# A change to a kernel

A Trainium2 kernel in raw Bass. Each change is traced through the code before it is run; then its result is given, and at the end why.

## The inputs

From the reference program:

~~~python
D_MODEL = 1024
BATCH = 1
SEQ = 1024
DEPTH = 1
HEAD_DIM = 64
ATTN_HEADS = 8
ATTN_KV_HEADS = 2
ATTN_GROUP = ATTN_HEADS // ATTN_KV_HEADS
WINDOW = 128
ATTN_WIDTH = ATTN_HEADS * HEAD_DIM
ATTN_KV_WIDTH = ATTN_KV_HEADS * HEAD_DIM
RET_HEADS = 4
RET_HEAD_DIM = 128
RET_WIDTH = RET_HEADS * RET_HEAD_DIM
RET_CHUNK = 128
PEER_HEADS = 8
PEER_N_KEYS = 128
PEER_N_EXPERTS = PEER_N_KEYS * PEER_N_KEYS
PEER_QUERY_DIM = 256
PEER_HALF_DIM = PEER_QUERY_DIM // 2
PEER_TOPK = 16
PEER_BLOCK = 128
DEEPNORM_ALPHA = (2 * DEPTH) ** 0.25
DEEPNORM_BETA = (8 * DEPTH) ** -0.25
LN_EPS = 1e-5
GN_EPS = 1e-5
IN_SPLITS = (ATTN_WIDTH, ATTN_KV_WIDTH, ATTN_KV_WIDTH, RET_WIDTH, RET_WIDTH, RET_WIDTH, RET_WIDTH, D_MODEL, D_MODEL)
IN_WIDTH = sum(IN_SPLITS)
V_COLUMN_GROUPS = (2, 5)
kernel_name = "hybrid_swa_retention_peer_deepnorm"
_drawn_inputs = setup_inputs
def setup_inputs(seed: int = 0) -> dict:
    key = jax.random.key(seed)
    ks = jax.random.split(key, 16)
    f32 = jnp.float32
    def normal(k, shape, scale):
        return jax.random.normal(k, shape, f32) * scale
    col_scale = np.concatenate([np.full((w,), DEEPNORM_BETA if i in V_COLUMN_GROUPS else 1.0, np.float32)
                                for i, w in enumerate(IN_SPLITS)])
    return {
        "x": normal(ks[0], (BATCH, SEQ, D_MODEL), 1.0),
        "w_in": normal(ks[1], (DEPTH, D_MODEL, IN_WIDTH), D_MODEL ** -0.5) * jnp.asarray(col_scale),
        "attn_sinks": normal(ks[2], (DEPTH, ATTN_HEADS), 0.5),
        "ret_gn_gain": 1.0 + normal(ks[3], (DEPTH, RET_WIDTH), 0.02),
        "w_attn_branch": normal(ks[4], (DEPTH, ATTN_WIDTH, D_MODEL), DEEPNORM_BETA * ATTN_WIDTH ** -0.5),
        "w_ret_branch": normal(ks[5], (DEPTH, RET_WIDTH, D_MODEL), DEEPNORM_BETA * RET_WIDTH ** -0.5),
        "w_out": normal(ks[6], (DEPTH, D_MODEL, D_MODEL), DEEPNORM_BETA * D_MODEL ** -0.5),
        "ln_mix_gain": 1.0 + normal(ks[7], (DEPTH, D_MODEL), 0.02),
        "ln_mix_bias": normal(ks[8], (DEPTH, D_MODEL), 0.02),
        "w_peer_query": normal(ks[9], (DEPTH, D_MODEL, PEER_HEADS * PEER_QUERY_DIM), D_MODEL ** -0.5),
        "peer_sub_keys": normal(ks[10], (DEPTH, 2, PEER_N_KEYS, PEER_HALF_DIM), PEER_HALF_DIM ** -0.5),
        "peer_down": normal(ks[11], (DEPTH, PEER_N_EXPERTS, D_MODEL), D_MODEL ** -0.5),
        "peer_up": normal(ks[12], (DEPTH, PEER_N_EXPERTS, D_MODEL), DEEPNORM_BETA),
        "ln_ffn_gain": 1.0 + normal(ks[13], (DEPTH, D_MODEL), 0.02),
        "ln_ffn_bias": normal(ks[14], (DEPTH, D_MODEL), 0.02),
    }
def setup_inputs(seed=0):
    import zlib
    import numpy as np
    out = dict(_drawn_inputs(seed))
    spreads = {}
    factors = {'attn_sinks': 4.683, 'ret_gn_gain': 5.16, 'ln_ffn_gain': 2.741, 'ln_ffn_bias': 2.873}
    for name, (base, spread) in spreads.items():
        noise = np.random.default_rng([zlib.crc32(name.encode()), seed]).standard_normal(out[name].shape)
        drawn = base * np.exp(spread * noise) if base else spread * noise
        out[name] = __import__('jax').numpy.asarray(drawn.astype(out[name].dtype))
    for name, factor in factors.items():
        out[name] = (out[name] * factor).astype(out[name].dtype)
    return out
~~~

## The kernel

This version passes the check below. Parts that the changes do not touch are left out, as marked.

~~~python
from contextlib import ExitStack
import concourse.bass as bass
import numpy as np
from concourse import mybir
F32 = mybir.dt.float32
U32 = mybir.dt.uint32
ALU = mybir.AluOpType
ACT = mybir.ActivationFunctionType
AX = mybir.AxisListType.X
P = 128
D = 1024
KD = D // P
S = 1024
TILES = 2
NT = TILES * P
BLOCKS = S // NT
HD, KVH, GROUP = 64, 2, 4
AH = KVH * GROUP
RH = 4
PH, TOPK, NK = 8, 16, 128
SLOTS = PH * TOPK
ALPHA = float(2.0 ** 0.25)
EPS = 1e-5
FAR = 1.0e30
LOWEST = -3.0e38
RING = 10
PAIR = 2
GROUPS = TILES * SLOTS // PAIR
TGROUPS = SLOTS // PAIR
_ROUNDS = -(-GROUPS // (RING // PAIR))
_SHORT = _ROUNDS * (RING // PAIR) - GROUPS
PLACE = [j for r in range(_ROUNDS) for j in range(RING // PAIR - ((r + 1) * _SHORT // _ROUNDS > r * _SHORT // _ROUNDS))]
WRING = 3
BANKS = 6
PARTS = (
    [("kv",), ("qa", 0), ("qa", 1), ("scores", 0, 0), ("qr", 0), ("turn", 0, 0), ("scores", 0, 1),
     ("qr", 1), ("pv", 0, 0), ("turn", 0, 1), ("scores", 1, 0), ("kr", 0), ("pv", 0, 1), ("turn", 1, 0),
     ("scores", 1, 1), ("kr", 1), ("pv", 1, 0), ("turn", 1, 1), ("vr", 0), ("pv", 1, 1), ("vr", 1),
# ... lines 39 to 41 left out
       for p in ([("gate", m), ("gate", m + 1)] if m else []) + [("branch", m), ("branch", m + 1)]]
    + [("out", n) for n in range(4)] + [("norm", 0), ("x1turn", 0), ("norm", 1), ("x1turn", 1)]
    + [p for h in range(PH) for p in (("query", h), ("halves", h))]
    + [("pick", 0, s) for s in range(6)] + [("publish",)]
)
TAIL = tuple(("pick", 1, s) for s in range(6))
PAIRS = [p for p in PARTS if p[0] in ("kv", "qa", "qr", "kr", "vr", "gr", "gate", "out", "query")
         or (p[0] == "branch" and p[1] % 2 == 0)]
PAIR_AT = {p: n for n, p in enumerate(PAIRS)}
for _m in range(1, KD, 2):
    PAIR_AT[("branch", _m)] = PAIR_AT[("branch", _m - 1)]
USES = []
for _p in PARTS:
    _n = {"scores": 2, "turn": 2, "ret_scores": 2, "ret_out": 2, "x1turn": 2, "norm": 0, "pick": 0, "publish": 0}
    USES += [(*_p, i) for i in range(_n.get(_p[0], 1))]
USE_AT = {u: n for n, u in enumerate(USES)}
LAST_USE = [USE_AT[(p[0], p[1] + 1, 0) if p[0] == "branch" else (*p, 0)] for p in PAIRS]
BANK_USES = [len(range(b, len(USES), BANKS)) for b in range(BANKS)]
BUF_PAIRS = [len(range(b, len(PAIRS), WRING)) for b in range(WRING)]
C_IDENT, C_DIST, C_RMASK, C_QDEC, C_KDEC, C_IOTA, C_END = np.cumsum([0, P, 2 * P, RH * P, RH * P, RH, TOPK]).tolist()
R_MG, R_MB, R_FG, R_FB, R_GN, R_SINK, R_END = np.cumsum([0, D, D, D, D, RH * P, AH]).tolist()
def log_gammas():
    return np.log1p(-(2.0 ** (-5.0 - np.arange(RH, dtype=np.float32)))).astype(np.float32)
# ... lines 65 to 70 left out
    pos = np.arange(P, dtype=np.float32)
# ... lines 72 to 78 left out
def build(nc, xT_d, xn_d, w_d, keys_d, const_d, par_d, rows_d, out_d):
    slopes = [float(2.0 ** (-8.0 * (h + 1) / AH)) for h in range(AH)]
    chunk_decay = [float(np.exp(np.float32(P) * g)) for g in log_gammas()]
    with ExitStack() as ctx:
        def sb(name, shape, dt=F32):
            return ctx.enter_context(nc.sbuf_tensor(name, shape, dt))
        def sem(name):
            return ctx.enter_context(nc.semaphore(name))
        ps = ctx.enter_context(nc.psum_tensor("ps", [P, 8, 512], F32))
        acc = ps[:, BANKS:8, :].rearrange("p a b -> p (a b)")
        const = sb("const", [P, C_END])
# ... lines 90 to 94 left out
        iota = const[:, C_IOTA:C_END]
        par = sb("par", [P, R_END])
        keys = sb("keys", [P, 2, NK])
        weights = sb("weights", [P, WRING, 2, KD, P])
        rows = sb("rows", [P, RING, 2, D])
# ... lines 100 to 105 left out
        vr = sb("vr", [P, TILES, RH * P])
        gates = sb("gates", [P, 2, 2, NT])
        pick8k = sb("pick8k", [P, 2, D])
        probs = pick8k[:, 0, :].rearrange("p (j s) -> p j s", j=GROUP)
        probsT = pick8k[:, 1, :].rearrange("p (k n) -> p k n", k=2)
        cand = pick8k[:, :, :].rearrange("p a b -> p (a b)").rearrange("p (h c) -> p h c", h=PH)
        attnT = sb("attnT", [P, GROUP, NT])
        retT = pick8k[:, 1, :].rearrange("p (h n) -> p h n", h=RH)
        maskedT = sb("maskedT", [P, RH * P])
# ... lines 115 to 118 left out
        merged = sb("merged", [P, KD, NT])
        qT = merged[:, 0:GROUP, :]
        swish = merged[:, GROUP:, :].rearrange("p a b -> p (a b)").rearrange("p (t n) -> p t n", t=TILES)
        onehot = merged[:, :, :].rearrange("p a b -> p (a b)").rearrange("p (s a) -> p s a", a=TOPK)
        queryT = attnT[:, 0:2, :]
        small = sb("small", [P, 32])
        stats = sb("stats", [P, RH, 6])
# ... lines 126 to 129 left out
        rest = vr[:, 0, :].rearrange("p (a c) -> p a c", a=2)
        val = maskedT[:, :].rearrange("p (t a h k) -> p t a h k", t=TILES, a=2, h=PH)
        idx = kd[:, :].bitcast(U32).rearrange("p (t a h k) -> p t a h k", t=TILES, a=2, h=PH)
        idxf, posf = (qd[:, 2 * i:2 * i + 2, :] for i in range(2))
        part_e = ret[:, 0:2 * SLOTS].rearrange("p (a s) -> p a s", a=2)
        posu = ret[:, 2 * SLOTS:].bitcast(U32).rearrange("p (a s) -> p a s", a=2)
        topv = sb("topv", [P, PH, TOPK])
        topp = sb("topp", [P, SLOTS], U32)
# ... lines 138 to 141 left out
        gate = sb("gate", [P, TILES, SLOTS])
# ... lines 143 to 147 left out
        fstats = sb("fstats", [P, 2, 6])
        fmv = sb("fmv", [P, 2])
        frstd = sb("frstd", [P, 1])
        const_landed = sem("const_landed")
        landed = [sem(f"weights_landed{b}") for b in range(WRING)]
        xT_landed, xn_landed = sem("xT_landed"), sem("xn_landed")
        bank_full = sem("bank_full")
        emptied = [sem(f"bank_emptied{b}") for b in range(BANKS)]
        state_zeroed = sem("state_zeroed")
        max_ready, exp_done, probs_ready = sem("max_ready"), sem("exp_done"), sem("probs_ready")
        qd_ready, ret_ready, x1_ready = sem("qd_ready"), sem("ret_ready"), sem("x1_ready")
        gdiff_ready, gexp_done = sem("gdiff_ready"), sem("gate_exp_done")
        swish_exp = sem("swish_exp")
        mix_step, fin_step = sem("mix_step"), sem("fin_step")
# ... lines 162 to 168 left out
        def at(b, per, n):
            return b * per + n
        def started(b):
            return not isinstance(b, int) or b > 0
        def filled(b, *use):
            return at(b, len(USES), USE_AT[use] + 1)
        def bank_no(*use):
            return USE_AT[use] % BANKS
        def bank_of(*use):
            return ps[:, bank_no(*use), :]
        def free(b, *use):
            return at(b, BANK_USES[bank_no(*use)], USE_AT[use] // BANKS + 1)
        def stands(b, *uses):
            last = {bank_no(*u): u for u in sorted(uses, key=USE_AT.get)}
            return [(emptied[n], free(b, *u) + 1) for n, u in last.items()]
        def buffer(g, i):
            return PLACE[g] * PAIR + i
        def arrived(b, g):
            return at(b, 16 * PLACE.count(PLACE[g]), 16 * PLACE[:g + 1].count(PLACE[g]))
        def used_before(b, g):
            n = max([m for m in range(g) if PLACE[m] == PLACE[g]], default=None)
            if n is None:
                return at(b, GROUPS, max(m for m in range(GROUPS) if PLACE[m] == PLACE[g]) + 1 - GROUPS) if started(b) else None
            return at(b, GROUPS, n + 1)
        def settle(eng):
            eng.sem_inc(passed[eng is pool_engine], 1)
        def spread(g, mix, done):
            goal = min(len(PARTS), max(0, g - len(TAIL) + 1) * len(PARTS) // (GROUPS - len(TAIL) - 4))
            while done[0] < goal:
                next(mix)
                done[0] += 1
        block = ctx.enter_context(nc.Block())
        @block.sync
        def _(sp):
            sp.dma_start(const[:, :], const_d).then_inc(const_landed, 16)
            def loads(b):
                if started(b):
                    sp.wait_ge(bank_full, at(b, len(USES), 0))
                sp.dma_start(xT[:, :, :], xT_d[bass.ds(b, 1)].rearrange("b p k n -> (b p) k n")).then_inc(xT_landed, 16)
                for n, pair in enumerate(PAIRS):
                    if n >= WRING:
                        sp.wait_ge(bank_full, at(b, len(USES), LAST_USE[n - WRING] + 1))
                    elif started(b):
                        last = max(m for m in range(len(PAIRS)) if m % WRING == n)
                        sp.wait_ge(bank_full, at(b - 1, len(USES), LAST_USE[last] + 1))
                    sp.dma_start(weights[:, n % WRING].rearrange("p u k c -> p (u k c)"),
                                 w_d[n]).then_inc(landed[n % WRING], 16)
                    if isinstance(b, int) and n == 0:
                        sp.dma_start(par[:, :], par_d).then_inc(const_landed, 16)
                        sp.dma_start(keys[:, :, :], keys_d).then_inc(const_landed, 16)
                    if pair == ("gate", 5):
                        sp.wait_ge(bank_full, filled(b, "ret_turn", 1, 0))
                        sp.dma_start(x1n[:, :, :],
                                     xn_d[bass.ds(b, 1)].rearrange("b p t d -> (b p) t d")).then_inc(xn_landed, 16)
            loads(0)
            with sp.Fori(1, BLOCKS) as b:
                loads(b)
        @block.gpsimd
        def _(pool):
            def gathers(b):
                for g in range(GROUPS):
                    t, s0 = g // TGROUPS, (g % TGROUPS) * PAIR
                    if g % TGROUPS == 0:
                        pool.wait_ge(published, at(b, TILES, t + 1))
                    if used_before(b, g) is not None:
                        pool.wait_ge(up_done, used_before(b, g))
                        settle(pool)
                    for i in range(PAIR):
                        buf = buffer(g, i)
                        pool.indirect_dma_start(
                            out=rows[:, buf].rearrange("p a d -> p (a d)"), out_offset=None, in_=rows_d,
                            in_offset=bass.IndirectOffsetOnAxis(ap=expert[:, t, s0 + i:s0 + i + 1], axis=0),
                        ).then_inc(gathered[buf], 16)
            gathers(0)
            with pool.Fori(1, BLOCKS) as b:
                gathers(b)
        @block.scalar
        def _(act):
            def copy(out, use, b, scale=1.0, part=None):
                act.wait_ge(bank_full, filled(b, *use))
                bank = bank_of(*use)
                act.activation(out, bank if part is None else bank[part], ACT.Copy, scale=scale).then_inc(emptied[bank_no(*use)], 1)
            def mixer(b, parts=PARTS):
                for part in parts:
# ... lines 253 to 283 left out
                    elif kind in ("gr", "gate"):
# ... lines 285 to 290 left out
                        elif started(b):
                            for bank_emptied, turn in stands(b - 1, ("branch", KD - 2 + n, 0)):
                                act.wait_ge(bank_emptied, turn)
                        ins = act.activation(gates[:, n % 2].rearrange("p a n -> p (a n)"), bank, ACT.Exp, scale=-1.0)
                        if kind == "gate":
                            ins.then_inc(emptied[bank_no(*part, 0)], 1)
                        else:
                            ins.then_inc(swish_exp, 1)
                    elif kind == "ret_turn":
                        c = pos[0]
                        act.wait_ge(bank_full, filled(b, *part, 0))
                        bank = bank_of(*part, 0)
                        act.activation(retT[:, :, c * P:c * P + P],
                                             bank.rearrange("p (h n) -> p h n", h=RH), ACT.Copy).then_inc(emptied[bank_no(*part, 0)], 1)
                    elif kind == "x1turn":
                        t = pos[0]
                        for i in range(2):
                            act.wait_ge(bank_full, filled(b, *part, i))
                            bank = bank_of(*part, i)
                            act.activation(xT[:, 4 * i:4 * i + 4, t * P:t * P + P],
                                                 bank.rearrange("p (k n) -> p k n", k=4), ACT.Copy).then_inc(emptied[bank_no(*part, i)], 1)
                    elif kind == "query":
                        copy(queryT[:, :, :].rearrange("p a n -> p (a n)"), (*part, 0), b)
                    elif kind == "pick" and pos[1] == 5:
                        t = pos[0]
                        act.wait_ge(gdiff_ready, at(b, TILES, t + 1))
                        act.activation(topv[:, :, :], topv[:, :, :], ACT.Exp).then_inc(gexp_done, 1)
                    yield
            def peer(b, mix):
                done = [0]
                tail = mixer(b, TAIL)
                for g in range(GROUPS):
                    act.wait_ge(dots_done, at(b, GROUPS, g + 1))
                    if g > 1:
                        act.wait_ge(diag_ready, at(b, GROUPS, g - 1))
                    act.activation(hact[:, g % 2, :], hdot[:, g % 2, :], ACT.Gelu).then_inc(gelu_done, 1)
                    if g < len(TAIL):
                        next(tail)
                    if mix:
                        spread(g, mix, done)
# ... lines 331 to 333 left out
            def store(b, t):
                act.wait_ge(out_ready, at(b, TILES, t + 1))
                act.dma_start(out_d[bass.ds(b, 1), t].rearrange("b p d -> (b p) d"), y[:, :]).then_inc(stored, 16)
            act.sem_inc(stored, 16)
            act.wait_ge(const_landed, 48)
            for _ in mixer(0):
                pass
            with act.Fori(0, BLOCKS - 1) as b:
                peer(b, mixer(b + 1))
            peer(BLOCKS - 1, None)
            act.wait_ge(stored, 16 * (TILES * BLOCKS + 1))
        @block.tensor
        def _(pe):
            def mixer(b, parts=PARTS):
                for part in parts:
                    kind, *pos = part
                    if part in PAIR_AT:
                        n = PAIR_AT[part]
                        if kind != "branch" or pos[0] % 2 == 0:
                            pe.wait_ge(landed[n % WRING], at(b, 16 * BUF_PAIRS[n % WRING], 16 * (n // WRING + 1)))
                        w = weights[:, n % WRING]
                    if part == ("kv",):
                        pe.wait_ge(xT_landed, at(b, 16, 16))
                    last = None
                    if kind in ("qa", "qr", "kr", "gate", "query", "kv", "vr", "gr"):
                        if part == ("query", 0):
                            for bank_emptied, turn in stands(b, *(("x1turn", t, i) for t in range(TILES) for i in range(2))):
# ... lines 361 to 503 left out
            def up(b, g):
                t, s0 = g // TGROUPS, (g % TGROUPS) * PAIR
                if g == TGROUPS:
                    pe.wait_ge(acc_read, at(b, TILES, 1))
                pe.wait_ge(diag_ready, at(b, GROUPS, g + 1))
                for i in range(PAIR):
                    buf = buffer(g, i)
                    for n in range(2):
                        last = pe.matmul(acc[:, n * 512:n * 512 + 512], diag[:, g % 2, i, :],
                                         rows[:, buf, 1, n * 512:n * 512 + 512],
                                         start=s0 + i == 0, stop=s0 + i == SLOTS - 1, skip_group_check=True)
                last.then_inc(up_done, 1)
            def peer(b, mix):
                done = [0]
                for g in range(GROUPS):
                    if mix:
                        spread(g, mix, done)
                    if g:
                        up(b, g - 1)
                up(b, GROUPS - 1)
            pe.wait_ge(const_landed, 48)
            for _ in mixer(0):
                pass
            with pe.Fori(0, BLOCKS - 1) as b:
# ... lines 528 to 530 left out
        def _(dve):
            def mixer(b, parts=PARTS):
                chain = 0 if parts is PARTS else MIX_STEPS
                def count():
                    nonlocal chain
                    chain += 1
                    return at(b, MIX_STEPS + TAIL_STEPS, chain)
                def top16(vals, ids, src, scratch):
                    dve.max(vals[:, 0:8], src).then_inc(mix_step, 1)
                    dve.wait_ge(mix_step, count())
                    settle(dve)
                    dve.max_index(ids[:, 0:8], vals[:, 0:8], src)
                    dve.match_replace(scratch, vals[:, 0:8], src, LOWEST).then_inc(mix_step, 1)
                    dve.wait_ge(mix_step, count())
                    settle(dve)
                    dve.max(vals[:, 8:16], scratch).then_inc(mix_step, 1)
                    dve.wait_ge(mix_step, count())
                    settle(dve)
                    return dve.max_index(ids[:, 8:16], vals[:, 8:16], scratch)
                for part in parts:
                    kind, *pos = part
                    first = isinstance(b, int) and b == 0
                    if kind == "kv":
                        dve.wait_ge(bank_full, filled(b, *part, 0))
                        bank = bank_of(*part, 0)
                        dve.tensor_copy(kT[:, 0, :], kT[:, 2, :])
# ... lines 557 to 560 left out
                    elif kind == "scores":
                        c, h = pos
                        lo = P if first and c == 0 else 0
                        for i in range(2):
                            dve.wait_ge(bank_full, filled(b, *part, i))
                            bank = bank_of(*part, i)
                            for j in range(2):
                                ins = dve.scalar_tensor_tensor(
                                    out=probs[:, 2 * i + j, lo:], in0=dist[:, lo:], scalar=-slopes[h * GROUP + 2 * i + j],
                                    in1=bank[:, j * NT + lo:(j + 1) * NT], op0=ALU.mult, op1=ALU.add)
                            ins.then_inc(emptied[bank_no(*part, i)], 1)
                        for bank_emptied, turn in stands(b, (*part, 0), (*part, 1)):
                            dve.wait_ge(bank_emptied, turn)
                        dve.tensor_reduce(small[:, 0:4], probs[:, :, lo:], AX, ALU.max).then_inc(mix_step, 1)
                        dve.wait_ge(mix_step, count())
                        sinks = par[:, R_SINK + h * GROUP:R_SINK + (h + 1) * GROUP]
                        dve.tensor_tensor(small[:, 0:4], small[:, 0:4], sinks, ALU.max).then_inc(mix_step, 1)
                        dve.wait_ge(mix_step, count())
                        dve.tensor_scalar(small[:, 4:8], small[:, 0:4], -1.0, None, ALU.mult)
                        dve.tensor_tensor(small[:, 8:12], sinks, small[:, 0:4], ALU.subtract).then_inc(max_ready, 1)
                        dve.wait_ge(exp_done, at(b, 2 * KVH, c * KVH + h + 1))
                        dve.tensor_tensor(small[:, 20:24], small[:, 12:16], small[:, 16:20], ALU.add).then_inc(mix_step, 1)
                        dve.wait_ge(mix_step, count())
                        dve.reciprocal(small[:, 24:28], small[:, 20:24]).then_inc(mix_step, 1)
# ... lines 585 to 673 left out
                    elif kind == "out":
# ... lines 675 to 680 left out
                        dve.scalar_tensor_tensor(out=to, in0=to, scalar=ALPHA,
                                                       in1=bank.rearrange("p (t n) -> p t n", t=TILES),
                                                       op0=ALU.mult, op1=ALU.add).then_inc(emptied[bank_no(*part, 0)], 1)
                    elif kind == "norm":
                        t = pos[0]
                        for bank_emptied, turn in stands(b, *(("out", n, 0) for n in range(4))):
                            dve.wait_ge(bank_emptied, turn)
                        for i in range(2):
                            ins = dve.bn_stats(stats[:, i, :], x1n[:, t, i * 512:i * 512 + 512])
                        ins.then_inc(mix_step, 1)
                        dve.wait_ge(mix_step, count())
                        settle(dve)
# ... lines 693 to 695 left out
                        dve.tensor_scalar(x1n[:, t, :], x1n[:, t, :], mv[:, 0, 0:1], rstd[:, 0:1],
                                               ALU.subtract, ALU.mult).then_inc(mix_step, 1)
                        dve.wait_ge(mix_step, count())
                        dve.tensor_tensor(x1n[:, t, :], x1n[:, t, :], par[:, R_MG:R_MB], ALU.mult).then_inc(mix_step, 1)
                        dve.wait_ge(mix_step, count())
                        dve.tensor_tensor(x1n[:, t, :], x1n[:, t, :], par[:, R_MB:R_FG], ALU.add).then_inc(x1_ready, 1)
                    elif kind == "halves":
                        h = pos[0]
                        dve.wait_ge(bank_full, filled(b, *part, 0))
                        bank = bank_of(*part, 0)
                        settle(dve)
                        for t in range(TILES):
                            for half in range(2):
                                ins = top16(val[:, t, half, h, :], idx[:, t, half, h, :],
                                            bank[:, (t * 2 + half) * P:(t * 2 + half + 1) * P],
                                            rest[:, half, 0:P])
                        ins.then_inc(emptied[bank_no(*part, 0)], 1)
                    elif kind == "pick":
                        t, s = pos
                        if s == 0:
                            if t == 0:
                                for bank_emptied, turn in stands(b, ("halves", PH - 1, 0)):
                                    dve.wait_ge(bank_emptied, turn)
                            dve.tensor_tensor(
                                cand.rearrange("p h (i j) -> p h i j", i=TOPK),
                                val[:, t, 0].unsqueeze(3).to_broadcast([P, PH, TOPK, TOPK]),
                                val[:, t, 1].unsqueeze(2).to_broadcast([P, PH, TOPK, TOPK]), ALU.add).then_inc(mix_step, 1)
                            dve.wait_ge(mix_step, count())
                            dve.tensor_copy(idxf[:, :, :], idx[:, t].rearrange("p a h k -> p a (h k)")).then_inc(mix_step, 1)
                            dve.wait_ge(mix_step, count())
                            settle(dve)
                        elif s in (1, 2):
                            for h in range(PH // 2 * (s - 1), PH // 2 * s):
                                ins = top16(topv[:, h, :], topp[:, h * TOPK:(h + 1) * TOPK], cand[:, h, :],
                                            rest[:, h % 2, :])
                            ins.then_inc(mix_step, 1)
                            dve.wait_ge(mix_step, count())
                            if s == 1:
                                settle(dve)
                        elif s in (3, 4):
                            a = s - 3
                            dve.tensor_scalar(posu[:, a, :], topp[:, :], *((4, None, ALU.logical_shift_right)
                                                   if a == 0 else (TOPK - 1, None, ALU.bitwise_and))).then_inc(mix_step, 1)
                            dve.wait_ge(mix_step, count())
                            dve.tensor_copy(posf[:, a, :], posu[:, a, :]).then_inc(mix_step, 1)
                            dve.wait_ge(mix_step, count())
                            dve.tensor_tensor(onehot, posf[:, a, :].unsqueeze(2).to_broadcast([P, SLOTS, TOPK]),
                                                   iota.unsqueeze(1).to_broadcast([P, SLOTS, TOPK]), ALU.is_equal).then_inc(mix_step, 1)
                            dve.wait_ge(mix_step, count())
                            hot = onehot.rearrange("p (h s) a -> p h s a", h=PH)
                            ids = idxf[:, a, :].rearrange("p (h a) -> p h a", h=PH)
                            dve.tensor_tensor(hot, hot, ids.unsqueeze(2).to_broadcast([P, PH, TOPK, TOPK]), ALU.mult).then_inc(mix_step, 1)
                            dve.wait_ge(mix_step, count())
                            dve.tensor_reduce(part_e[:, a, :], onehot, AX, ALU.add).then_inc(mix_step, 1)
                            dve.wait_ge(mix_step, count())
                        else:
                            dve.scalar_tensor_tensor(out=expert_next[:, t, :], in0=part_e[:, 0, :], scalar=float(NK),
                                                     in1=part_e[:, 1, :], op0=ALU.mult, op1=ALU.add)
                            dve.tensor_copy(gsum[:, 0, :], topv[:, :, 0]).then_inc(mix_step, 1)
                            dve.wait_ge(mix_step, count())
                            dve.tensor_tensor(topv[:, :, :], topv[:, :, :],
                                              gsum[:, 0, :].unsqueeze(2).to_broadcast([P, PH, TOPK]),
                                              ALU.subtract).then_inc(gdiff_ready, 1)
                            dve.wait_ge(gexp_done, at(b, TILES, t + 1))
                            dve.tensor_reduce(gsum[:, 0, :], topv[:, :, :], AX, ALU.add).then_inc(mix_step, 1)
                            dve.wait_ge(mix_step, count())
                            dve.reciprocal(gsum[:, 1, :], gsum[:, 0, :]).then_inc(mix_step, 1)
                            dve.wait_ge(mix_step, count())
                            dve.tensor_tensor(gate_next[:, t, :].rearrange("p (h k) -> p h k", h=PH), topv[:, :, :],
                                                   gsum[:, 1, :].unsqueeze(2).to_broadcast([P, PH, TOPK]), ALU.mult).then_inc(mix_step, 1)
                            dve.wait_ge(mix_step, count())
                    elif kind == "publish":
# ... lines 768 to 785 left out
            def publish(t):
                dve.tensor_copy(gate[:, t, :], gate_next[:, t, :])
                dve.tensor_copy(x1[:, t, :], x1n[:, t, :])
                dve.tensor_copy(expert[:, t, :], expert_next[:, t, :]).then_inc(published, 1)
            def finish(b, t):
                n = 0
                def count():
                    nonlocal n
                    n += 1
                    return at(b, FIN_STEPS * TILES, FIN_STEPS * t + n)
                dve.wait_ge(up_done, at(b, GROUPS, TGROUPS * (t + 1)))
                dve.wait_ge(stored, at(b, 16 * TILES, 16 * (t + 1)))
                dve.scalar_tensor_tensor(out=y[:, :], in0=x1[:, t, :], scalar=ALPHA, in1=acc,
                                         op0=ALU.mult, op1=ALU.add).then_inc(acc_read, 1)
                dve.wait_ge(acc_read, at(b, TILES, t + 1))
                for i in range(2):
                    ins = dve.bn_stats(fstats[:, i, :], y[:, i * 512:i * 512 + 512])
                ins.then_inc(fin_step, 1)
                dve.wait_ge(fin_step, count())
                settle(dve)
                dve.bn_aggr(fmv[:, :], fstats[:, :, :].rearrange("p a s -> p (a s)")).then_inc(fin_step, 1)
                dve.wait_ge(fin_step, count())
                inverse_root(fin_step, count, frstd[:, :], fmv[:, 1:2], roottmp[:, 0:1])
                dve.tensor_scalar(y[:, :], y[:, :], fmv[:, 0:1], frstd[:, 0:1], ALU.subtract, ALU.mult).then_inc(fin_step, 1)
                dve.wait_ge(fin_step, count())
                dve.tensor_tensor(y[:, :], y[:, :], par[:, R_FG:R_FB], ALU.mult).then_inc(fin_step, 1)
                dve.wait_ge(fin_step, count())
                dve.tensor_tensor(y[:, :], y[:, :], par[:, R_FB:R_GN], ALU.add).then_inc(out_ready, 1)
                assert n == FIN_STEPS
            MIX_STEPS, TAIL_STEPS, FIN_STEPS = 247, 42, 16
            def dots(b, g):
                t = g // TGROUPS
                for i in range(PAIR):
                    buf = buffer(g, i)
                    dve.wait_ge(gathered[buf], arrived(b, g))
                    ins = dve.tensor_tensor_reduce(rows[:, buf, 0, :], rows[:, buf, 0, :], x1[:, t, :], 1.0, 0.0,
                                                   ALU.mult, ALU.add, hdot[:, g % 2, i:i + 1])
                ins.then_inc(dots_done, 1)
            def diagonals(b, g):
                t, s0 = g // TGROUPS, (g % TGROUPS) * PAIR
                dve.wait_ge(gelu_done, at(b, GROUPS, g + 1))
                if g > 1:
                    dve.wait_ge(up_done, at(b, GROUPS, g - 1))
                for i in range(PAIR):
                    ins = dve.tensor_scalar(diag[:, g % 2, i, :], ident, hact[:, g % 2, i:i + 1],
                                            gate[:, t, s0 + i:s0 + i + 1], ALU.mult, ALU.mult)
                ins.then_inc(diag_ready, 1)
            def peer(b, mix):
                done = [0]
                tail = mixer(b, TAIL)
                for g in range(GROUPS):
                    dots(b, g)
                    if g:
                        diagonals(b, g - 1)
                    if g < len(TAIL):
                        next(tail)
                    elif g == len(TAIL):
                        publish(1)
                    if mix:
                        spread(g - 1, mix, done)
                    if g == TGROUPS + 1:
                        finish(b, 0)
                diagonals(b, GROUPS - 1)
                finish(b, 1)
            dve.wait_ge(const_landed, 48)
            for bank in range(BANKS):
                dve.sem_inc(emptied[bank], 1)
            dve.memset(small[:, :], 0.0)
# ... lines 854 to 863 left out
def kernel(**inputs):
# ... lines 865 to 871 left out
    qa, ka, va, qr, kr, vr, gr, ga, gb = (a["w_in"][0][:, splits[i]:splits[i + 1]] for i in range(9))
    def unit(w):
        return w.reshape(-1, P, P).transpose(1, 0, 2)
    heads = _np.concatenate([_np.r_[j * HD:(j + 1) * HD, (j + GROUP) * HD:(j + GROUP + 1) * HD] for j in range(GROUP)])
    qa = qa[:, heads]
    wa, wr = a["w_attn_branch"][0][heads], a["w_ret_branch"][0]
    wo, wq = a["w_out"][0], a["w_peer_query"][0]
    def col(w, n):
        return unit(w[:, n * P:(n + 1) * P])
    def pair(p):
        kind, i = p[0], p[1] if len(p) > 1 else 0
        if kind == "kv":
            return col(ka, 0), col(va, 0)
        if kind == "gate":
            return col(ga, i), col(gb, i)
        if kind == "branch":
            return tuple(_np.concatenate([col(wa, m), col(wr, m)], axis=1) for m in (i, i + 1))
        w = {"qa": qa, "qr": qr, "kr": kr, "vr": vr, "gr": gr, "out": wo, "query": wq}[kind]
        return col(w, 2 * i), col(w, 2 * i + 1)
    weights = _np.stack([_np.stack(pair(p), axis=1).reshape(P, 2 * D) for p in PAIRS])
    par = _np.concatenate([a[n][0] for n in ("ln_mix_gain", "ln_mix_bias", "ln_ffn_gain", "ln_ffn_bias",
                                             "ret_gn_gain", "attn_sinks")])
# ... lines 894 to 904 left out
    args = [nc.dram_tensor(k, v.shape, _mybir.dt.from_np(v.dtype), kind="ExternalInput").ap()
            for k, v in arrays.items()]
    out = nc.dram_tensor("out_dram", (BLOCKS, TILES, P, D), F32, kind="ExternalOutput").ap()
# ... lines 908 to 911 left out
~~~

## The check

Each version is built for the chip and then run in the instruction-level simulator with its race detector on. The run must end, and the outputs must be finite and agree with the reference within bounds. A version can fail by a data race, a semaphore race, a deadlock, NaN or inf, wrong values, a read of memory that it has not written, or a refusal by the build. The simulator fills memory that was never written with NaN and refuses most reads of bytes that still belong to an earlier tile. The race detector takes semaphore waits and drains, with what follows from them, as order. Queue order serves between TensorE's matmuls and transposes, except in the row-tile case below; on another engine it does not order a compute instruction's write after an earlier compute instruction's read, whatever the distance. It also counts as data races, when nothing orders them, two engines on one PSUM bank and 32-partition quadrant, reads included; two matmuls from different row tiles of one tiling mode into one bank and quadrant; and two Pool instructions in which different Q7 cores both read or both write the same 16 partitions, the cores being counted from each operand's start partition. A wait on an engine's compute instruction covers its earlier compute instructions. Most reads of SBUF or PSUM bytes last written under another tensor's name are refused, padding included.

## Change 1, to the kernel above

~~~diff
--- before.py
+++ after.py
@@ -32,6 +32,7 @@
 PLACE = [j for r in range(_ROUNDS) for j in range(RING // PAIR - ((r + 1) * _SHORT // _ROUNDS > r * _SHORT // _ROUNDS))]
 WRING = 3
 BANKS = 6
+PICKS = ["rows", "columns", "softmax"]
 PARTS = (
     [("kv",), ("qa", 0), ("qa", 1), ("scores", 0, 0), ("qr", 0), ("turn", 0, 0), ("scores", 0, 1),
      ("qr", 1), ("pv", 0, 0), ("turn", 0, 1), ("scores", 1, 0), ("kr", 0), ("pv", 0, 1), ("turn", 1, 0),
@@ -42,9 +43,13 @@
        for p in ([("gate", m), ("gate", m + 1)] if m else []) + [("branch", m), ("branch", m + 1)]]
     + [("out", n) for n in range(4)] + [("norm", 0), ("x1turn", 0), ("norm", 1), ("x1turn", 1)]
     + [p for h in range(PH) for p in (("query", h), ("halves", h))]
-    + [("pick", 0, s) for s in range(6)] + [("publish",)]
+    + [("pick", 0, s) for s in PICKS] + [("publish",)]
 )
-TAIL = tuple(("pick", 1, s) for s in range(6))
+TAIL = tuple([("rank", h) for h in range(PH)] + [("pick", 1, s) for s in PICKS])
+TAIL_EVERY = 2
+TAIL_GROUPS = TAIL_EVERY * len(TAIL)
+_LONG = ("halves", "kv", "qa", "qr", "kr", "vr", "gr", "gate", "out", "query", "scores", "ret_out", "norm")
+EFFORT = np.cumsum([4 if p[0] in _LONG or p[0] == "pick" else 2 for p in PARTS]).tolist()
 PAIRS = [p for p in PARTS if p[0] in ("kv", "qa", "qr", "kr", "vr", "gr", "gate", "out", "query")
          or (p[0] == "branch" and p[1] % 2 == 0)]
 PAIR_AT = {p: n for n, p in enumerate(PAIRS)}
@@ -52,7 +57,7 @@
     PAIR_AT[("branch", _m)] = PAIR_AT[("branch", _m - 1)]
 USES = []
 for _p in PARTS:
-    _n = {"scores": 2, "turn": 2, "ret_scores": 2, "ret_out": 2, "x1turn": 2, "norm": 0, "pick": 0, "publish": 0}
+    _n = {"scores": 2, "turn": 2, "ret_scores": 2, "ret_out": 2, "x1turn": 2, "norm": 0, "rank": 0, "pick": 0, "publish": 0}
     USES += [(*_p, i) for i in range(_n.get(_p[0], 1))]
 USE_AT = {u: n for n, u in enumerate(USES)}
 LAST_USE = [USE_AT[(p[0], p[1] + 1, 0) if p[0] == "branch" else (*p, 0)] for p in PAIRS]
@@ -108,7 +113,7 @@
         pick8k = sb("pick8k", [P, 2, D])
         probs = pick8k[:, 0, :].rearrange("p (j s) -> p j s", j=GROUP)
         probsT = pick8k[:, 1, :].rearrange("p (k n) -> p k n", k=2)
-        cand = pick8k[:, :, :].rearrange("p a b -> p (a b)").rearrange("p (h c) -> p h c", h=PH)
+        cand = pick8k[:, 0, 0:2 * TOPK * TOPK].rearrange("p (h c) -> p h c", h=2)
         attnT = sb("attnT", [P, GROUP, NT])
         retT = pick8k[:, 1, :].rearrange("p (h n) -> p h n", h=RH)
         maskedT = sb("maskedT", [P, RH * P])
@@ -119,7 +124,8 @@
         merged = sb("merged", [P, KD, NT])
         qT = merged[:, 0:GROUP, :]
         swish = merged[:, GROUP:, :].rearrange("p a b -> p (a b)").rearrange("p (t n) -> p t n", t=TILES)
-        onehot = merged[:, :, :].rearrange("p a b -> p (a b)").rearrange("p (s a) -> p s a", a=TOPK)
+        kept = merged[:, :, :].rearrange("p a b -> p (a b)").rearrange("p (h a n) -> p h a n", h=PH, a=2)
+        onehot = gates[:, :, :, :].rearrange("p a b n -> p (a b n)").rearrange("p (s a) -> p s a", a=TOPK)
         queryT = attnT[:, 0:2, :]
         small = sb("small", [P, 32])
         stats = sb("stats", [P, RH, 6])
@@ -148,13 +154,14 @@
         fstats = sb("fstats", [P, 2, 6])
         fmv = sb("fmv", [P, 2])
         frstd = sb("frstd", [P, 1])
-        const_landed = sem("const_landed")
+        const_landed, par_landed, keys_landed = sem("const_landed"), sem("par_landed"), sem("keys_landed")
         landed = [sem(f"weights_landed{b}") for b in range(WRING)]
         xT_landed, xn_landed = sem("xT_landed"), sem("xn_landed")
         bank_full = sem("bank_full")
         emptied = [sem(f"bank_emptied{b}") for b in range(BANKS)]
         state_zeroed = sem("state_zeroed")
         max_ready, exp_done, probs_ready = sem("max_ready"), sem("exp_done"), sem("probs_ready")
+        scores_kept = sem("scores_kept")
         qd_ready, ret_ready, x1_ready = sem("qd_ready"), sem("ret_ready"), sem("x1_ready")
         gdiff_ready, gexp_done = sem("gdiff_ready"), sem("gate_exp_done")
         swish_exp = sem("swish_exp")
@@ -193,14 +200,16 @@
         def settle(eng):
             eng.sem_inc(passed[eng is pool_engine], 1)
         def spread(g, mix, done):
-            goal = min(len(PARTS), max(0, g - len(TAIL) + 1) * len(PARTS) // (GROUPS - len(TAIL) - 4))
+            if g < TAIL_GROUPS:
+                return
+            share = EFFORT[-1] * (g - TAIL_GROUPS + 1) / (GROUPS - TAIL_GROUPS - 4)
+            goal = sum(effort <= share for effort in EFFORT)
             while done[0] < goal:
                 next(mix)
                 done[0] += 1
         block = ctx.enter_context(nc.Block())
         @block.sync
         def _(sp):
-            sp.dma_start(const[:, :], const_d).then_inc(const_landed, 16)
             def loads(b):
                 if started(b):
                     sp.wait_ge(bank_full, at(b, len(USES), 0))
@@ -214,8 +223,10 @@
                     sp.dma_start(weights[:, n % WRING].rearrange("p u k c -> p (u k c)"),
                                  w_d[n]).then_inc(landed[n % WRING], 16)
                     if isinstance(b, int) and n == 0:
-                        sp.dma_start(par[:, :], par_d).then_inc(const_landed, 16)
-                        sp.dma_start(keys[:, :, :], keys_d).then_inc(const_landed, 16)
+                        sp.dma_start(const[:, :], const_d).then_inc(const_landed, 16)
+                    if isinstance(b, int) and n == WRING - 1:
+                        sp.dma_start(par[:, :], par_d).then_inc(par_landed, 16)
+                        sp.dma_start(keys[:, :, :], keys_d).then_inc(keys_landed, 16)
                     if pair == ("gate", 5):
                         sp.wait_ge(bank_full, filled(b, "ret_turn", 1, 0))
                         sp.dma_start(x1n[:, :, :],
@@ -309,9 +320,14 @@
                             bank = bank_of(*part, i)
                             act.activation(xT[:, 4 * i:4 * i + 4, t * P:t * P + P],
                                                  bank.rearrange("p (k n) -> p k n", k=4), ACT.Copy).then_inc(emptied[bank_no(*part, i)], 1)
+                    elif kind == "halves":
+                        h = pos[0]
+                        act.wait_ge(bank_full, filled(b, *part, 0))
+                        bank = bank_of(*part, 0)
+                        act.activation(kept[:, h].rearrange("p a n -> p (a n)"), bank[:, 2 * NK:], ACT.Copy).then_inc(scores_kept, 1)
                     elif kind == "query":
                         copy(queryT[:, :, :].rearrange("p a n -> p (a n)"), (*part, 0), b)
-                    elif kind == "pick" and pos[1] == 5:
+                    elif kind == "pick" and pos[1] == "softmax":
                         t = pos[0]
                         act.wait_ge(gdiff_ready, at(b, TILES, t + 1))
                         act.activation(topv[:, :, :], topv[:, :, :], ACT.Exp).then_inc(gexp_done, 1)
@@ -324,7 +340,7 @@
                     if g > 1:
                         act.wait_ge(diag_ready, at(b, GROUPS, g - 1))
                     act.activation(hact[:, g % 2, :], hdot[:, g % 2, :], ACT.Gelu).then_inc(gelu_done, 1)
-                    if g < len(TAIL):
+                    if g < TAIL_GROUPS and g % TAIL_EVERY == 0:
                         next(tail)
                     if mix:
                         spread(g, mix, done)
@@ -335,7 +351,6 @@
                 act.wait_ge(out_ready, at(b, TILES, t + 1))
                 act.dma_start(out_d[bass.ds(b, 1), t].rearrange("b p d -> (b p) d"), y[:, :]).then_inc(stored, 16)
             act.sem_inc(stored, 16)
-            act.wait_ge(const_landed, 48)
             for _ in mixer(0):
                 pass
             with act.Fori(0, BLOCKS - 1) as b:
@@ -354,6 +369,10 @@
                         w = weights[:, n % WRING]
                     if part == ("kv",):
                         pe.wait_ge(xT_landed, at(b, 16, 16))
+                    if isinstance(b, int) and part == ("turn", 0, 0):
+                        pe.wait_ge(const_landed, 16)
+                    if isinstance(b, int) and part == ("halves", 0):
+                        pe.wait_ge(keys_landed, 16)
                     last = None
                     if kind in ("qa", "qr", "kr", "gate", "query", "kv", "vr", "gr"):
                         if part == ("query", 0):
@@ -521,7 +540,6 @@
                     if g:
                         up(b, g - 1)
                 up(b, GROUPS - 1)
-            pe.wait_ge(const_landed, 48)
             for _ in mixer(0):
                 pass
             with pe.Fori(0, BLOCKS - 1) as b:
@@ -547,6 +565,16 @@
                     dve.wait_ge(mix_step, count())
                     settle(dve)
                     return dve.max_index(ids[:, 8:16], vals[:, 8:16], scratch)
+                def combine(t, h):
+                    sums = cand[:, h % 2, :]
+                    dve.tensor_tensor(sums.rearrange("p (i j) -> p i j", i=TOPK),
+                                      val[:, t, 0, h].unsqueeze(2).to_broadcast([P, TOPK, TOPK]),
+                                      val[:, t, 1, h].unsqueeze(1).to_broadcast([P, TOPK, TOPK]), ALU.add).then_inc(mix_step, 1)
+                    dve.wait_ge(mix_step, count())
+                    settle(dve)
+                    top16(topv[:, h, :], topp[:, h * TOPK:(h + 1) * TOPK], sums, rest[:, 0, :]).then_inc(mix_step, 1)
+                    dve.wait_ge(mix_step, count())
+                    settle(dve)
                 for part in parts:
                     kind, *pos = part
                     first = isinstance(b, int) and b == 0
@@ -561,6 +589,9 @@
                     elif kind == "scores":
                         c, h = pos
                         lo = P if first and c == 0 else 0
+                        if first and (c, h) == (0, 0):
+                            dve.wait_ge(const_landed, 16)
+                            dve.wait_ge(par_landed, 16)
                         for i in range(2):
                             dve.wait_ge(bank_full, filled(b, *part, i))
                             bank = bank_of(*part, i)
@@ -704,50 +735,43 @@
                         dve.wait_ge(bank_full, filled(b, *part, 0))
                         bank = bank_of(*part, 0)
                         settle(dve)
-                        for t in range(TILES):
-                            for half in range(2):
-                                ins = top16(val[:, t, half, h, :], idx[:, t, half, h, :],
-                                            bank[:, (t * 2 + half) * P:(t * 2 + half + 1) * P],
-                                            rest[:, half, 0:P])
+                        for half in range(2):
+                            ins = top16(val[:, 0, half, h, :], idx[:, 0, half, h, :],
+                                        bank[:, half * NK:(half + 1) * NK], rest[:, half, 0:NK])
+                            if half == 0:
+                                dve.wait_ge(scores_kept, at(b, PH, h + 1))
+                                settle(dve)
                         ins.then_inc(emptied[bank_no(*part, 0)], 1)
+                        combine(0, h)
+                    elif kind == "rank":
+                        h = pos[0]
+                        for half in range(2):
+                            top16(val[:, 1, half, h, :], idx[:, 1, half, h, :], kept[:, h, half, :],
+                                  rest[:, half, 0:NK])
+                        combine(1, h)
                     elif kind == "pick":
                         t, s = pos
-                        if s == 0:
-                            if t == 0:
-                                for bank_emptied, turn in stands(b, ("halves", PH - 1, 0)):
-                                    dve.wait_ge(bank_emptied, turn)
-                            dve.tensor_tensor(
-                                cand.rearrange("p h (i j) -> p h i j", i=TOPK),
-                                val[:, t, 0].unsqueeze(3).to_broadcast([P, PH, TOPK, TOPK]),
-                                val[:, t, 1].unsqueeze(2).to_broadcast([P, PH, TOPK, TOPK]), ALU.add).then_inc(mix_step, 1)
-                            dve.wait_ge(mix_step, count())
+                        if s == "rows":
                             dve.tensor_copy(idxf[:, :, :], idx[:, t].rearrange("p a h k -> p a (h k)")).then_inc(mix_step, 1)
                             dve.wait_ge(mix_step, count())
-                            settle(dve)
-                        elif s in (1, 2):
-                            for h in range(PH // 2 * (s - 1), PH // 2 * s):
-                                ins = top16(topv[:, h, :], topp[:, h * TOPK:(h + 1) * TOPK], cand[:, h, :],
-                                            rest[:, h % 2, :])
-                            ins.then_inc(mix_step, 1)
-                            dve.wait_ge(mix_step, count())
-                            if s == 1:
-                                settle(dve)
-                        elif s in (3, 4):
-                            a = s - 3
+                        if s in ("rows", "columns"):
+                            a = int(s == "columns")
                             dve.tensor_scalar(posu[:, a, :], topp[:, :], *((4, None, ALU.logical_shift_right)
                                                    if a == 0 else (TOPK - 1, None, ALU.bitwise_and))).then_inc(mix_step, 1)
                             dve.wait_ge(mix_step, count())
                             dve.tensor_copy(posf[:, a, :], posu[:, a, :]).then_inc(mix_step, 1)
                             dve.wait_ge(mix_step, count())
-                            dve.tensor_tensor(onehot, posf[:, a, :].unsqueeze(2).to_broadcast([P, SLOTS, TOPK]),
-                                                   iota.unsqueeze(1).to_broadcast([P, SLOTS, TOPK]), ALU.is_equal).then_inc(mix_step, 1)
-                            dve.wait_ge(mix_step, count())
-                            hot = onehot.rearrange("p (h s) a -> p h s a", h=PH)
-                            ids = idxf[:, a, :].rearrange("p (h a) -> p h a", h=PH)
-                            dve.tensor_tensor(hot, hot, ids.unsqueeze(2).to_broadcast([P, PH, TOPK, TOPK]), ALU.mult).then_inc(mix_step, 1)
-                            dve.wait_ge(mix_step, count())
-                            dve.tensor_reduce(part_e[:, a, :], onehot, AX, ALU.add).then_inc(mix_step, 1)
-                            dve.wait_ge(mix_step, count())
+                            for part_no in range(2):
+                                slots = slice(part_no * SLOTS // 2, (part_no + 1) * SLOTS // 2)
+                                dve.tensor_tensor(onehot, posf[:, a, slots].unsqueeze(2).to_broadcast([P, SLOTS // 2, TOPK]),
+                                                  iota.unsqueeze(1).to_broadcast([P, SLOTS // 2, TOPK]), ALU.is_equal).then_inc(mix_step, 1)
+                                dve.wait_ge(mix_step, count())
+                                hot = onehot.rearrange("p (h s) a -> p h s a", h=PH // 2)
+                                ids = idxf[:, a, slots].rearrange("p (h a) -> p h a", h=PH // 2)
+                                dve.tensor_tensor(hot, hot, ids.unsqueeze(2).to_broadcast([P, PH // 2, TOPK, TOPK]), ALU.mult).then_inc(mix_step, 1)
+                                dve.wait_ge(mix_step, count())
+                                dve.tensor_reduce(part_e[:, a, slots], onehot, AX, ALU.add).then_inc(mix_step, 1)
+                                dve.wait_ge(mix_step, count())
                         else:
                             dve.scalar_tensor_tensor(out=expert_next[:, t, :], in0=part_e[:, 0, :], scalar=float(NK),
                                                      in1=part_e[:, 1, :], op0=ALU.mult, op1=ALU.add)
@@ -812,7 +836,7 @@
                 dve.wait_ge(fin_step, count())
                 dve.tensor_tensor(y[:, :], y[:, :], par[:, R_FB:R_GN], ALU.add).then_inc(out_ready, 1)
                 assert n == FIN_STEPS
-            MIX_STEPS, TAIL_STEPS, FIN_STEPS = 247, 42, 16
+            MIX_STEPS, TAIL_STEPS, FIN_STEPS = 218, 109, 16
             def dots(b, g):
                 t = g // TGROUPS
                 for i in range(PAIR):
@@ -837,9 +861,10 @@
                     dots(b, g)
                     if g:
                         diagonals(b, g - 1)
-                    if g < len(TAIL):
-                        next(tail)
-                    elif g == len(TAIL):
+                    if g < TAIL_GROUPS:
+                        if g % TAIL_EVERY == 0:
+                            next(tail)
+                    elif g == TAIL_GROUPS:
                         publish(1)
                     if mix:
                         spread(g - 1, mix, done)
@@ -847,7 +872,6 @@
                         finish(b, 0)
                 diagonals(b, GROUPS - 1)
                 finish(b, 1)
-            dve.wait_ge(const_landed, 48)
             for bank in range(BANKS):
                 dve.sem_inc(emptied[bank], 1)
             dve.memset(small[:, :], 0.0)
~~~

### Trace

1. The hunks, in order.
- `PICKS`, `PARTS`, `TAIL`: six pick steps become three. `TAIL` gains eight `rank` parts, one every second group (`TAIL_GROUPS` = 22). `EFFORT` is new.
- `USES`: `rank` takes no bank.
- `cand` shrinks to `pick8k[:, 0, 0:512]`. `kept` takes `merged`, and `onehot` moves to `gates`.
- New semaphores `par_landed`, `keys_landed`, `scores_kept`.
- `spread` paces by `EFFORT`.
- SP: the `const` load follows pair 0; `par` and `keys` follow pair 2.
- ScalarE: `halves` copies `bank[:, 2 * NK:]` into `kept[:, h]`. The tail condition changes and the `const_landed` wait goes.
- TensorE: waits on `const_landed` and `keys_landed` replace the opening wait.
- VectorE: new `combine`, constant waits in `scores`, `halves` for tile 0 only, new `rank`, `pick` in two slot halves.
- Step constants 218 and 109; the tail condition in `peer`; VectorE's opening wait goes.

2. Shapes and operands. `kept` is 8 × 2 × 128 = 2048 fp32, which equals `merged` (8 × 256). `gates` holds 2 × 2 × 256 = 1024 = 64 slots × 16, matching `SLOTS // 2`. `cand[:, h % 2, :]` has 256 columns and so does `rest[:, 0, :]` (512 / 2). The ScalarE copy reads fp32 PSUM columns 256–511 and writes 256 SBUF columns, which is legal. All new names are views of existing tensors, so no space is added.

3. Step counts. `top16` makes 3 increments of `mix_step`, and `combine` makes 1 + 3 + 1 = 5.
- Old: `halves` 4 × 3 × 8 = 96. Picks 2 + 13 + 13 + 5 + 5 + 4 = 42, which equals the old `TAIL_STEPS`. The remainder is 247 − 96 − 42 = 109.
- New: `halves` (6 + 5) × 8 = 88. Picks: rows 1 + 2 + 6 = 9, columns 8, softmax 4, total 21. The sum 109 + 88 + 21 = 218 matches.
- Tail: `rank` 11 × 8 = 88, plus 21, gives 109, which matches.

4. Does `spread` finish? The divisor is 128 − 22 − 4 = 102. At g = 123 the share is `EFFORT[-1] * 102 / 102`, exact, so the goal is `len(PARTS)`. It cannot exceed that for g up to 127, since the sum counts list entries. VectorE passes g − 1, up to 126, and also reaches the end. The tail advances at g = 0, 2, …, 20, eleven parts. `publish(1)` follows at g = 22, well before Pool needs `published` for tile 1 at g = 64.

5. The `halves` bank, run for b = 0, h = 0. Let F = `filled(0, "halves", 0, 0)`.
- ScalarE: `act.wait_ge(bank_full, filled(b, *part, 0))`, then `act.activation(kept[:, h]..., bank[:, 2 * NK:], ACT.Copy).then_inc(scores_kept, 1)`. This reads columns 256–511 on all 128 partitions.
- VectorE: `dve.wait_ge(bank_full, filled(b, *part, 0))`, `settle(dve)`, then `top16` on `bank[:, 0:128]`. Its `dve.max`, `dve.max_index` and `dve.match_replace` read columns 0–127 of the same bank, on all four quadrants.
- Both engines are released by the same value F.

Is either read ordered before the other? The line `dve.wait_ge(scores_kept, at(b, PH, h + 1))` stands under `if half == 0:`, after the first `top16` call. It therefore orders the copy before half 1's reads, and before the increment of `emptied`, so TensorE cannot refill the bank under the copy. It does not stand before half 0's three reads. The waits inside `top16` are on `mix_step`, which only VectorE increments in the printed lines. In `halves`, ScalarE waits on no VectorE semaphore before its copy. `settle` only increments `passed`.

Could an earlier VectorE wait cover the copy? The copy cannot start before F, and between its wait for F and its first read VectorE has no wait on ScalarE. The TensorE lines of `halves` are left out, but they can only decide when F is reached.

The Trainium skill, "PSUM — Partial Sum Buffer", states that two engines on one bank and quadrant collide, a ScalarE read with a VectorE read included, even at disjoint columns. The check counts the same pair as a data race. The pair recurs for h = 4 (wait value 5), h = 7 (value 8) and in the last block (values 57 to 64). It is first met at b = 0, h = 0, on every schedule, because no semaphore links the accesses.

6. Does anything fail earlier, through the removed `const_landed` waits?
- TensorE waits for `const_landed` 16 at `("turn", 0, 0)` and for `keys_landed` 16 at `("halves", 0)`. Each semaphore now has a single DMA, so 16 is unambiguous. `isinstance(b, int)` holds for `mixer(0)`.
- VectorE's first printed reads of `dist` and `sinks` are in `("scores", 0, 0)`, behind `const_landed` and `par_landed`.
- ScalarE's printed lines read neither `const` nor `par`. Its lines 253–283, the rest of VectorE's `kv` part and lines 854–863 are left out.
The printed lines show no earlier fault.

7. `kept` in `merged`. The last earlier readers are the `out` matmuls (left out). ScalarE's wait on `bank_full` for the later `halves` matmul covers earlier TensorE instructions. VectorE's reads in `rank` follow its waits on `scores_kept`, up to value 8 for b = 0. The next block's write of `qT` is in left-out lines; it comes at ScalarE's g ≥ 22, after `dots_done` 23, which VectorE raises after the last `rank` at g = 14. That wait orders the write after the reads.

8. Same-engine order in `combine(0, h)`. Its `tensor_tensor` reads `val[:, 0, 1, h]`, written by `dve.max(vals[:, 8:16], scratch)`, which is followed by a `mix_step` wait. Its own wait also covers the preceding `max_index`, so `match_replace` into `rest[:, 0, :]` (overlapping `rest[:, 0, 0:NK]`) comes after half 0's last read. In `rank`, half 1 writes `rest[:, 1, 0:128]`, disjoint from the scratch that half 0's unwaited `max_index` reads. The closing wait of `combine` protects the next head's scratch and `sums`.

9. `onehot` in `gates`. Each of the three operations is followed by a `mix_step` wait, so part 1's write follows part 0's reduce. ScalarE's next write of `gates` comes in block b + 1 at g ≥ 22, behind `dots_done` 23, and the tail's last `onehot` use is at g = 18. For tile 0's picks the next write is a whole block later. The first `onehot` write follows VectorE's own earlier waits on `mix_step`.

10. `topv` and `cand`. ScalarE's Exp on `topv` is waited for through `gexp_done` before the tail's `combine(1, 0)` overwrites it. `val` and `idx` alias `maskedT` and `kd`, whose next writers start after the tail.

11. Weighing. Counts, shapes and pacing hold, and the printed constant waits cover the printed reads. The one fault found is certain: ScalarE's copy of columns 256–511 and VectorE's first `top16` on columns 0–127 read the same PSUM bank with no order between them, since the `scores_kept` wait comes one half too late. The forecast is a data race, a PSUM bank conflict, first at `("halves", 0)` of block 0.

Verdict before the run: it fails with a data race (chance of passing: 4 in 100).

### Result

The version failed with a data race.

~~~text
PsumBankConflict: PSUM bank conflict (core 0): DVE READ(ps) and the earlier Activation READ(ps) both use PSUM bank 0, partitions 0-31, and nothing orders them: the earlier instruction is Activation instruction #56 and engine DVE is only synchronized with Activation instructions through #55.
Prior Instruction I-2707 : ACT Activation wait:S[bank_full]>=67 out=[dt.float32@merged_set:[[2048, 128], [1, 256]]] in=[dt.float32@ps_set+256:[[4096, 128], [1, 256]], 0, 1, 0] func=ActivationFunctionType.Copy  update:S[scores_kept]++1
Current Instruction I-8204 : DVE Max out=[dt.float32@maskedT_set:[[512, 128], [1, 8]]] in=[dt.float32@ps_set:[[4096, 128], [1, 128]]]  update:S[mix_step]++1
~~~

## Trying a fix

Step 5 found this. I-2707, Activation #56, is the `kept` copy (`ps_set+256`, `bank_full` 67); I-8204, the DVE `Max`, is half 0's first read of bank 0. DVE knows Activation only through #55, so the `scores_kept` wait must precede half 0.

~~~diff
--- before.py
+++ after.py
@@ -735,11 +735,9 @@
                         dve.wait_ge(bank_full, filled(b, *part, 0))
                         bank = bank_of(*part, 0)
+                        dve.wait_ge(scores_kept, at(b, PH, h + 1))
                         settle(dve)
                         for half in range(2):
                             ins = top16(val[:, 0, half, h, :], idx[:, 0, half, h, :],
                                         bank[:, half * NK:(half + 1) * NK], rest[:, half, 0:NK])
-                            if half == 0:
-                                dve.wait_ge(scores_kept, at(b, PH, h + 1))
-                                settle(dve)
                         ins.then_inc(emptied[bank_no(*part, 0)], 1)
                         combine(0, h)
~~~

The wait now orders each ScalarE copy before all of VectorE's reads of that bank. The copy waits only for `bank_full`, so no cycle arises, and `mix_step` counts and space stay as they were. `settle` only increments `passed`, so dropping the middle `settle` opens nothing. The main risk is a second fault in left-out lines, around the moved constant loads or the new uses of `gates` and `merged`; that seems moderate. Chance of passing: 85 in 100.

The patched version passed the check.

The run confirms that the earlier `scores_kept` wait closes the race and that the risk named in the forecast did not come; the patched version was not run on a chip. The patch cures the fault. It gives up only the overlap of the copy with half 0's reads, which was the fault itself. The `bank_full` wait kept in VectorE's `halves` is now implied by `scores_kept`. `rank` reads SBUF and needs no mending.

## Why change 1 failed

By the Trainium skill, "PSUM — Partial Sum Buffer", a bank and quadrant admit one engine at a time, reads included. Before the change, in the printed lines, only VectorE read the bank while it held a `halves` result, so no order between readers was needed there. A chip would be harmed too when the reads overlap (not run): the page reports `PSUM_COLLISION`, status 1004, and mostly wrong data for colliding readers.

The trace in hindsight. Step 5 decided the case. One number in it is false: `BLOCKS = S // NT` is 1024 / 256 = 4, so the last block is b = 3 and its `scores_kept` waits run from 25 to 32, not 57 to 64. In step 9, "a whole block later" can hold only of ScalarE's writes: the same block's tail writes `onehot` again from g = 16, after VectorE's own waits. The verdict rested on neither. Steps 6, 7, 9 and 10 rested partly on left-out lines (ScalarE's mixer, the `qT` write, the next writers of `maskedT` and `kd`). The patched version differs from the failing one only in VectorE's `halves`, so the check found no fault in the counts 218 and 109, the pacing, the moved constant waits or the aliases `kept`, `onehot` and `cand`.

To carry over. When a change lets a second engine access a PSUM bank, check that waits, direct or through a chain, order the two engines' accesses to one bank and 32-partition quadrant, reads included. Disjoint columns and a shared wait on the producer do not order the two readers.
